# A change to a kernel

A Trainium2 kernel in raw Bass. Each change is traced through the code before it is run; then its result is given, and at the end why.

## The inputs

From the reference program:

~~~python
D_MODEL = 1024
BATCH = 1
SEQ = 512
DEPTH = 1
HEAD_DIM = 64
N_ATTN_HEADS = 8
N_KV_GROUPS = 2
HEADS_PER_GROUP = N_ATTN_HEADS // N_KV_GROUPS
ATTN_WIDTH = N_ATTN_HEADS * HEAD_DIM
CONV_WIDTH = D_MODEL - ATTN_WIDTH
KV_WIDTH = N_KV_GROUPS * HEAD_DIM
N_BRANCH = 3
CMP_BLOCK = 32
CMP_STRIDE = 16
CMP_HIDDEN = 4 * HEAD_DIM
SEL_BLOCK = 64
SEL_TOPK = 16
WINDOW = 512
Q_BLOCK = 128
CONV_K = 3
D_FF = 4 * D_MODEL
IN_WIDTH = ATTN_WIDTH + 6 * KV_WIDTH + N_BRANCH * N_ATTN_HEADS + 3 * CONV_WIDTH
EPS = 1e-6
NEG = -1e30
FORCE_BONUS = 1e4
CHUNK = 64
N_MOD = 6
M_HEADS = 4
M_QK_DIM = 128
M_V_DIM = 256
M_QK_WIDTH = M_HEADS * M_QK_DIM
M_V_WIDTH = M_HEADS * M_V_DIM
CONV_WIDTH_2 = 4
A_HEADS = 8
Q_LORA = 384
KV_LORA = 256
QK_NOPE = 128
QK_ROPE = 64
V_HEAD = 128
A_V_WIDTH = A_HEADS * V_HEAD
ROPE_THETA = 10000.0
N_BRANCHES = 2
IN_SIZES = (M_QK_WIDTH, M_QK_WIDTH, M_V_WIDTH, M_V_WIDTH, M_HEADS, M_HEADS,
            Q_LORA, KV_LORA, QK_ROPE, N_BRANCHES * D_MODEL)
def setup_inputs(seed=0):
    out = dict(first_inputs(seed))
    for name, value in second_inputs(seed + 1).items():
        if name != "x":
            out[name + "_2"] = value
    return out
def setup_inputs(seed=0):
    import zlib
    import numpy as np
    out = dict(_drawn_inputs(seed))
    spreads = {}
    factors = {'g_q': 7.37,
     'g_k': 8.0,
     'b_cmp1': 8.0,
     'b_cmp2': 7.417,
     'g_out': 3.832,
     'g_ffn_norm': 3.667,
     'mod_b_2': 4.92,
     'norm1_g_2': 8.0,
     'conv_w_2': 2.841,
     'conv_b_2': 200.0,
     'igate_b_2': 200.0,
     'fgate_b_2': 7.639,
     'q_norm_g_2': 8.0,
     'kv_norm_g_2': 8.0,
     'w_uq_2': 4.741,
     'norm2_g_2': 7.352,
     'b_group_2': 7.872,
     'b_router_2': 26.764,
     'final_norm_g_2': 21.048}
    for name, (base, spread) in spreads.items():
        noise = np.random.default_rng([zlib.crc32(name.encode()), seed]).standard_normal(out[name].shape)
        drawn = base * np.exp(spread * noise) if base else spread * noise
        out[name] = __import__('jax').numpy.asarray(drawn.astype(out[name].dtype))
    for name, factor in factors.items():
        out[name] = (out[name] * factor).astype(out[name].dtype)
    return out
~~~

## The kernel

This version passes the check below. Parts that the changes do not touch are left out, as marked.

~~~python
from contextlib import ExitStack
import concourse.bass as bass
import numpy as np
from concourse import mybir
F32 = mybir.dt.float32
F32R = mybir.dt.float32r
I32 = mybir.dt.int32
ALU = mybir.AluOpType
ACT = mybir.ActivationFunctionType
AX = mybir.AxisListType
P = 128
T = 512
D = 1024
NT = T // P
# ... lines 15 to 46 left out
def mixer_pieces():
    return ([("qk", j) for j in range(4)] + [("om", j) for j in range(4)] + [("vm", j) for j in range(4)]
            + [("c3", j) for j in range(3)]
            + [(n, j) for j in range(4) for n in ("gm", "bm")]
            + [("qn", 0), ("qn", 1), ("qr",), ("va",), ("kn",)]
            + [(n, j) for j in range(4) for n in ("ga", "ba")]
            + [("wout", j) for j in range(4)])
def split_pieces():
    return first_pieces() + ffn_pieces() + mixer_pieces()
def all_pieces():
    out = list(first_pieces())
    for i, p in enumerate(ffn_pieces()):
        out.append(p)
        if i < MOD_PIECES:
            out.append(("mod", i))
    return out + mixer_pieces()
def columns(fields):
    at, out = 0, {}
    for name, n in fields:
        out[name] = (at, at + n)
        at += n
    out["_"] = (0, at)
    return out
PAR = columns([("g_mix", 8), ("g_ffn", 8), ("g_out", 8), ("g_q", 1), ("g_k", 3), ("b_cmp1", 4), ("pe", 32),
               ("conv_w", 12), ("w_cmp2", 256), ("b_cmp2", 128), ("c", 8), ("mod_b", 48)])
PAR2 = columns([("g_1", 8), ("g_2", 8), ("conv_w2", 32), ("conv_b2", 8), ("g_cq", 3), ("g_ckv", 2), ("b_if", 8), ("b_gr", 36)])
TAB3 = columns([("dec", 32), ("iota", NBLK), ("thr", 8), ("tok", 2 * NT), ("iota_r", BS), ("iota_b", NBLK + 2), ("final_g", D)])
TAB3_N = TAB3["final_g"][0]
SMW = columns([("gl", KT * 24)])
SMW2 = columns([("if", KT * 8), ("gr", KT * 36)])
TAB2 = columns([("cos", NT * 32), ("sin", NT * 32), ("causal", T), ("chunk", T)])
CON = columns([("ident", P), ("tri", P), ("one", 1), ("mhalf", 1)])
BIAS = columns([("alibi", NH * T), ("cmpb", NT * NH * 32), ("cmpm", NT * 32)])
CMP_STEPS = {0: (("cmpk", 0), ("cmpv", 0)), 4: (("cmpkT", 0),), 8: (("cS", 0), ("cS", 1)), 12: (("cP", 0), ("cP", 1)),
             16: (("cO", 0), ("cO", 1)), 20: (("cO", 2), ("cO", 3))}
def plan_groups():
    g = [("h0", f, "v") for f in range(KT)]
    g += [("gl", 0, "a")]
    for n in ("kcvc", "ksvs", "kwvw"):
        g += [(n, t, "a") for t in range(2)]
        g += [("glT", 0, "a")] if n == "kcvc" else []
    g += [("cT", c, "v") for c in range(4)]
    g += [(("q", j), t, "a") for j in range(2) for t in range(2)]
    g += [("cmp1", 0, "v"), ("kT", 0, "v"), ("kT", 1, "v"), ("cmp1", 1, "v"), ("kT", 2, "v"), ("kT", 3, "v")]
    g += [("cmp1", 2, "v"), ("cmpT", 0, "v"), ("cmp1", 3, "v"), ("cmpT", 1, "v")]
    g += [("qT", h, "v") for h in range(NH)]
    for n in range(12):
        g += [(w, i, "v") for w, i in CMP_STEPS.get(4 * n, ())]
        i, k = divmod(n, 6)
        g += [(("hc", "cg", "bg")[k // 2], 2 * i + k % 2, "a" if k < 2 else "v")]
    g += [("csq", 0, "v")]
    g += [("aT", f, "v") for f in range(4)]
    g += [("wo", i, "v") for i in range(16)]
    g += [("h1", f, "v") for f in range(KT)]
    m = 0
    for r in range(FQ):
        for j in range(4):
            g += [("up", (r * 4 + j) * 2 + f, "a") for f in range(2)]
            if m < MOD_PIECES:
                g += [("mod", m, "v")]
                m += 1
        for j in range(4):
            g += [("down", (r * 4 + j) * 2 + t, "v") for t in range(2)]
            if m < MOD_PIECES:
                g += [("mod", m, "v")]
                m += 1
    g += [("h2", f, "v") for f in range(KT)]
    g += [("if", 0, "v")]
    g += [("qk", f, "a") for f in range(2)]
    g += [("ifT", 0, "v"), ("lb", 0, "v")]
    g += [("qk", f, "a") for f in range(2, 8)]
    g += [("om", t, "a") for t in range(8)]
    g += [("cum", 0, "v")]
    g += [("crow", h, "v") for h in range(MH)]
    g += [("vm", t, "a") for t in range(8)]
    g += [("c3", t, "a") for t in range(6)]
    g += [("yT", f, "v") for f in range(KT)]
    for j in range(4):
        g += [("gm", 2 * j + f, "a") for f in range(2)]
        g += [("bm", 2 * j + f, "v") for f in range(2)]
    g += [("cT2", f, "v") for f in range(5)]
# ... lines 128 to 137 stand in the diff
        g += [("ba", 2 * j + f, "v") for f in range(2)]
    g += [("g1r", i, "a") for i in range(2)]
    g += [("g2r", i, "a") for i in range(2)]
    g += [("wout", i, "v") for i in range(8)]
    g += [("xT", n, "v" if n in (5, 7) else "a") for n in range(2 * NT)]
    g += [("gr", 0, "v"), ("grT", 0, "v")]
    g += [("cnt", 0, "v"), ("rank", 0, "v"), ("pstart", 0, "v"), ("slots", 0, "v")]
    return g
GROUPS = plan_groups()
GIDX = {(w, i): n for n, (w, i, _) in enumerate(GROUPS)}
GRING = 3
def last_groups():
    out = {}
    for p in first_pieces() + ffn_pieces() + [("mod", m) for m in range(MOD_PIECES)] + mixer_pieces():
        k = p[0]
        if k in ("kcvc", "ksvs", "kwvw"):
            out[p] = GIDX[k, 1]
        elif k == "q":
            out[p] = GIDX[p, 1]
        elif k == "cmp":
            out[p] = GIDX["cmp1", 2 * p[1] + p[2]]
        elif k in ("hc", "cg", "bg"):
            out[p] = GIDX[k, 2 * p[1] + 1]
        elif k == "wo":
            out[p] = GIDX[k, 4 * p[1] + 3]
        elif k == "mod":
            out[p] = GIDX[p]
        elif k in ("om", "vm", "c3", "gm", "bm", "ga", "ba", "wout"):
            out[p] = GIDX[k, 2 * p[1] + 1]
        elif k == "qk":
            out[p] = GIDX[k, 2 * p[1] + 1]
        elif k == "qn":
            out[p] = GIDX[k, 4 * p[1] + 3]
        elif k in ("qr", "kn", "va"):
            out[p] = GIDX[k, 3 if k == "qr" else 7]
        else:
            out[p] = GIDX[k, 2 * (4 * p[1] + p[2]) + 1]
    return out
LAST = last_groups()
def freed_count(n):
    e = GROUPS[n][2]
    return e, sum(1 for x in GROUPS[:n + 1] if x[2] == e)
def build(nc, x, wp, par_d, con_d, smw_d, bias_d, par2_d, smw2_d, tab2_d, tab3_d, wexp, out):
    with ExitStack() as ctx:
        def sb(name, n, dt=F32):
            return ctx.enter_context(nc.sbuf_tensor(name, [P, n], dt))
        sems = {}
        def S(name):
            if name not in sems:
                sems[name] = ctx.enter_context(nc.semaphore(name))
            return sems[name]
        X = sb("X", NT * D)
        raw = sb("raw", 2 * PIECE)
        par = sb("par", PAR["_"][1])
        con = sb("con", CON["_"][1])
        smh, sml = sb("smh", SMW2["_"][1], F32R), sb("sml", SMW2["_"][1], F32R)
        st = sb("st", 384)
        with ExitStack() as early:
            early.enter_context(nc.sbuf_tensor("below_keys", [P, 12416], F32))
            keys = early.enter_context(nc.sbuf_tensor("keys", [P, 4096], F32R))
        with ExitStack() as late:
            late.enter_context(nc.sbuf_tensor("below_route", [P, 13824], F32))
            route = late.enter_context(nc.sbuf_tensor("route", [P, 258], F32R))
        arena = sb("arena", 18560)
        with ExitStack() as dense:
            def part(name, n, dt=F32R):
                return dense.enter_context(nc.sbuf_tensor(name, [P, n], dt))
            wh, wl = part("wh", 2 * PIECE), part("wl", 2 * PIECE)
            Hh, Hl = part("Hh", KT * T), part("Hl", KT * T)
            Yh, Yl = part("Yh", KT * T), part("Yl", KT * T)
        dn_w = [sb(f"dn_w{i}", PIECE) for i in range(4)]
        gu_h, gu_l, gu_y, gu_z = (sb(n, 2 * PIECE) for n in ("gu_h", "gu_l", "gu_y", "gu_z"))
        smw = arena[:, 0:SMW["_"][1]]
        smw2 = arena[:, 0:SMW2["_"][1]]
        x_spill = nc.dram_tensor("x_spill", (P, NT * D), F32).ap()
# ... lines 213 to 336 left out
        va = Xv
        Ch, Cl = Yhv, Ylv
# ... lines 339 to 399 left out
        def wait_group(eng, what, i):
            eng.wait_ge(S("group_filled"), GIDX[what, i] + 1)
            return G[GIDX[what, i] % GRING]
        def free_group(ins, what, i):
            ins.then_inc(S("bank_freed_" + GROUPS[GIDX[what, i]][2]), 1)
        def wait_freed(eng, what, i):
            e, n = freed_count(GIDX[what, i])
            eng.wait_ge(S("bank_freed_" + e), n)
        def wait_used(eng, p):
            eng.wait_ge(S("group_filled"), LAST[p] + 1)
        def split_slot(s):
            a = (s % 2) * PIECE
            return slice(a, a + PIECE)
# ... lines 413 to 444 left out
        def _(sp):
# ... lines 446 to 454 left out
            for n, p in enumerate(ORDER):
# ... lines 456 to 481 left out
                if p == ("qr",):
# ... lines 483 to 485 left out
                if p == ("va",):
# ... lines 487 to 545 left out
        def _(pool):
# ... lines 547 to 551 left out
            def low(p):
                s = SPL[p]
                pool.wait_ge(S("high_split"), s + 1)
                whole, high, low_ = wait_raw(pool, p), wh[:, split_slot(s)].bitcast(F32), wl[:, split_slot(s)]
                for q in range(4):
                    part = slice(q * (PIECE // 4), (q + 1) * (PIECE // 4))
                    ins = pool.tensor_tensor(low_[:, part], whole[:, part], high[:, part], ALU.subtract)
# ... lines 559 to 657 left out
        def _(act):
# ... lines 659 to 664 left out
            def high(s):
                if s >= len(sp_list):
                    return
                if s >= 2:
                    wait_used(act, sp_list[s - 2])
                act.activation(wh[:, split_slot(s)], wait_raw(act, sp_list[s]), ACT.Copy).then_inc(S("high_split"), 1)
# ... lines 671 to 678 left out
            def norm_rows(n, dst, factor):
                act.wait_ge(S("rstd_x"), n + 1)
                for t in (1, 2):
                    act.activation(dst[:, t, :], Xv[:, t, :], ACT.Copy, scale=factor[:, t:t + 1]).then_inc(S("rows_normed"), 1)
            def transposed_high(what, n, dst, scale):
                for f in range(n):
                    b = wait_group(act, what, f)
                    act.activation(dst[:, f, :], b[:, :], ACT.Copy, scale=scale[:, f:f + 1]).then_inc(S(what + "_high"), 1)
# ... lines 687 to 691 left out
            act.activation(smh[:, 0:SMW["_"][1]], smw, ACT.Copy).then_inc(S("smh_done"), 1)
            high(0)
            act.wait_ge(S("par_loaded"), 16)
            transposed_high("h0", KT, Hhv, cols(par, PAR, "g_mix"))
            high(1)
            b = wait_group(act, "gl", 0)
            free_group(act.activation(gl_rows, b[0:24, :], ACT.Copy), "gl", 0)
            for s, what in enumerate(("kcvc", "ksvs", "kwvw")):
                if s:
                    high(s + 1)
                for t in range(2):
                    b = wait_group(act, what, t)
                    bv = b[:, :].rearrange("p (t n) -> p t n", t=2)
                    if s == 0:
                        ins = act.activation(Zk[:, 2 * t:2 * t + 2, 0:256], bv, ACT.Copy)
                    else:
                        act.activation(Zk[:, 2 * t:2 * t + 2, 128 + s * 128:256 + s * 128], bv[:, :, 0:128], ACT.Copy)
                        ins = act.activation(Zv[:, 2 * t:2 * t + 2, s - 1, :], bv[:, :, 128:256], ACT.Copy)
                    free_group(ins, what, t)
                if s == 0:
                    b = wait_group(act, "glT", 0)
                    own(act.activation(gates, b[:, 0:96].rearrange("p (t n) -> p t n", t=NT), ACT.Tanh, scale=0.5))
                    free_group(act.activation(gates, gates, ACT.Copy, scale=0.5, bias=0.5), "glT", 0)
            for j in range(2):
                high(4 + j)
                if j == 0:
                    wait_freed(act, "cT", 3)
                    for cc in range(2):
                        ins = act.activation(Yh[:, 0:1984].rearrange("p (c k g i) -> p c k g i", c=2, k=16, g=2)[:, cc],
                                             AR(14464, 1984).rearrange("p (c g k i) -> p c k g i", c=2, g=2, k=16)[:, cc], ACT.Copy)
                    ins.then_inc(S("blk_high"), 1)
                for t in range(2):
                    b = wait_group(act, ("q", j), t)
                    free_group(act.activation(Zq[:, 2 * t:2 * t + 2, j * 256:(j + 1) * 256], b[:, :].rearrange("p (t n) -> p t n", t=2), ACT.Copy), ("q", j), t)
            def keys_high(c4):
                b = wait_group(act, "kT", c4)
                act.activation(kTh[:, c4, :], b[:, :], ACT.Copy, scale=cols(par, PAR, "g_k")[:, 1 + c4 // 2:2 + c4 // 2]).then_inc(S("heads_high"), 1)
            def queries_high(h):
                b = wait_group(act, "qT", h)
                act.activation(qs(h), b[:, :], ACT.Copy, scale=gq).then_inc(S("heads_high"), 1)
            own(act.activation(gq, cols(par, PAR, "g_q"), ACT.Copy, scale=0.125))
            high(6)
            for c4 in range(2):
                keys_high(c4)
            high(7)
            for c4 in range(2, 4):
                keys_high(c4)
            high(8)
            high(9)
# ... lines 741 to 751 left out
            for t in range(len(units) + 3):
                if t % 8 == 0 and t < 48:
                    high(10 + t // 8)
                if t < len(units):
                    unit(t)
                if t == 4:
                    b = wait_group(act, "cmpkT", 0)
                    act.activation(kcTh, b[:, 0:64].rearrange("p (g i) -> p g i", g=2), ACT.Copy, scale=cols(par, PAR, "g_k")[:, 0:1]).then_inc(S("heads_high"), 1)
# ... lines 760 to 762 left out
                if t % 4 == 3 and t < 48 and (t // 4) % 6 < 2:
# ... lines 764 to 768 left out
                    free_group(act.activation(ctmp_h[:, f % 2, :], b[:, :], ACT.Copy), "hc", f)
                if t in (52, 54, 56, 58):
# ... lines 771 to 774 left out
                    act.activation(Yhv[:, 4 + f, :], conv[:, f, :], ACT.Copy, scale=cols(par, PAR, "g_out")[:, 4 + f:5 + f]).then_inc(S("conv_high"), 1)
# ... lines 776 to 781 left out
            high(16)
            transposed_high("aT", 4, Yhv, cols(par, PAR, "g_out"))
            high(17)
            high(18)
            high(19)
# ... lines 787 to 790 left out
            for r in range(FQ):
                for j in range(4):
                    high(s)
# ... lines 794 to 804 left out
                for j in range(4):
                    high(s)
# ... lines 807 to 812 left out
            act.activation(smh[:, 0:SMW2["gr"][0]], smw2[:, 0:SMW2["gr"][0]], ACT.Copy).then_inc(S("smh_done"), 1)
# ... lines 814 to 817 left out
            for i in range(8):
                if i % 2 == 0:
                    high(s)
                    s += 1
                b = wait_group(act, "qk", i)
                if i == 0:
                    act.wait_ge(S("xpad_zeroed"), 1)
                if i >= 2:
                    act.wait_ge(S("conv2_done"), i - 1)
                free_group(act.activation(xpad[:, i % 2, 3:515], b[:, :], ACT.Copy), "qk", i)
                if i >= 1:
                    act.wait_ge(S("conv2_done"), i)
                    act.activation(cth[:, (i - 1) % 2, :], cacc[:, (i - 1) % 2, :], ACT.Tanh, scale=0.5).then_inc(S("conv2_tanh"), 1)
            high(s)
            s += 1
            act.wait_ge(S("conv2_done"), 8)
            act.activation(cth[:, 1, :], cacc[:, 1, :], ACT.Tanh, scale=0.5).then_inc(S("conv2_tanh"), 1)
            act.wait_ge(S("fabs_ready"), 1)
            own(act.activation(flog, fabs, ACT.Exp, scale=-1.0))
            act.activation(flog, flog, ACT.Ln, bias=1.0).then_inc(S("flog_ready"), 1)
            for j in range(4):
                if j:
                    high(s)
                    s += 1
                for tp in range(2):
                    b = wait_group(act, "om", 2 * j + tp)
                    free_group(act.activation(To[:, 2 * tp:2 * tp + 2, j * PC:(j + 1) * PC], b[:, :].rearrange("p (t n) -> p t n", t=2), ACT.Tanh, scale=0.5), "om", 2 * j + tp)
            act.wait_ge(S("x_spilled"), 16)
            for j in range(4):
                high(s)
                s += 1
                for tp in range(2):
                    b = wait_group(act, "vm", 2 * j + tp)
                    free_group(act.activation(vm[:, 2 * tp:2 * tp + 2, j * PC:(j + 1) * PC], b[:, :].rearrange("p (t n) -> p t n", t=2), ACT.Copy), "vm", 2 * j + tp)
            def munit(u):
                h, q = munits[u]
                nk = (q + 1) * P
                act.wait_ge(S("decay_biased"), u + 1)
                act.activation(Eb[:, u % 2, 0:nk], Eb[:, u % 2, 0:nk], ACT.Exp, scale=-1.0, bias=nm[:, u:u + 1]).then_inc(S("decay_ready"), 1)
                act.activation(emn[:, u:u + 1], Bc[:, q, h:h + 1], ACT.Exp, scale=-1.0, bias=nm[:, u:u + 1]).then_inc(S("floor_ready"), 1)
            for t in range(len(munits) + 3):
                if t % 6 == 0 and t < 18:
                    high(s)
                    s += 1
                if t < len(munits):
                    munit(t)
                if t % 3 == 2 and t < 18:
                    i = t // 3
                    j, tp = divmod(i, 2)
                    b = wait_group(act, "c3", i)
                    free_group(act.activation(c3[:, 2 * tp:2 * tp + 2, j * PC:(j + 1) * PC], b[:, :].rearrange("p (t n) -> p t n", t=2), ACT.Copy), "c3", i)
            wait_freed(act, "c3", 5)
            for t in range(NT):
                own(act.activation(Eb[:, 0, 0:CQ], c3[:, t, 0:CQ], ACT.Square, accum_out=ssc[:, t:t + 1]))
                own(act.activation(Eb[:, 0, 0:CKV], c3[:, t, CQ:CQ + CKV], ACT.Square, accum_out=ssc[:, 4 + t:5 + t]))
            act.activation(ssc_done, mhalf, ACT.Copy).then_inc(S("ss_c"), 1)
            for f in range(KT):
                b = wait_group(act, "yT", f)
                act.activation(Yhv[:, f, :], b[:, :], ACT.Copy, scale=0.5).then_inc(S("yT_high"), 1)
            for j in range(4):
                high(s)
                s += 1
                for f in range(2):
                    i = 2 * j + f
                    b = wait_group(act, "gm", i)
                    if i >= 2:
                        wait_freed(act, "bm", i - 2)
                    free_group(act.activation(tg[:, f, :], b[:, :], ACT.Tanh, scale=0.5), "gm", i)
                high(s)
                s += 1
            for f in range(5):
                b = wait_group(act, "cT2", f)
                act.activation(Ch[:, f, :], b[:, :], ACT.Copy, scale=cols(par, PAR2, "g_cq")[:, f:f + 1] if f < 3 else cols(par, PAR2, "g_ckv")[:, f - 3:f - 2]).then_inc(S("cT2_high"), 1)
            for j in range(2):
                high(s)
                s += 1
                for h in range(4 * j, 4 * j + 4):
                    b = wait_group(act, "qn", h)
# ... lines 896 to 911 stand in the diff
                act.wait_ge(S("score_biased"), A0 + u + 1)
# ... lines 913 to 918 stand in the diff
                    q = (t - 11) // 8
                    for i in range(2):
                        b = wait_group(act, "yaT", 2 * q + i)
                        act.activation(Yhv[:, 4 * i:4 * i + 4, q * P:(q + 1) * P], b[:, :].rearrange("p (f n) -> p f n", f=4), ACT.Copy).then_inc(S("yaT_high"), 1)
            for j in range(4):
                high(s)
                s += 1
                for f in range(2):
                    i = 2 * j + f
                    b = wait_group(act, "ga", i)
                    if i >= 2:
                        wait_freed(act, "ba", i - 2)
                    free_group(act.activation(tga[:, f, :], b[:, :], ACT.Tanh, scale=0.5), "ga", i)
                high(s)
                s += 1
            for f in range(KT):
                act.wait_ge(S("merged_done"), f + 1)
                act.activation(Hhv[:, f, :], merged[:, f, :], ACT.Copy).then_inc(S("merged_high"), 1)
            for i in range(2):
                b = wait_group(act, "g1r", i)
                free_group(act.activation(g1row[:, i * 512:(i + 1) * 512], b[:, :], ACT.Copy, scale=0.5), "g1r", i)
            for i in range(2):
                b = wait_group(act, "g2r", i)
                r = slice(BS * i, BS * i + BS)
                free_group(act.activation(g2row[r, :], b[r, :], ACT.Copy, scale=0.5), "g2r", i)
            while s < len(sp_list):
                high(s)
                s += 1
            def turned(n):
                t, half = divmod(n, 2)
                b = wait_group(act, "xT", n)
                free_group(act.activation(xT[:, 4 * half:4 * half + 4, t * P:(t + 1) * P], b[:, :].rearrange("p (f n) -> p f n", f=4), ACT.Copy), "xT", n)
            wait_freed(act, "wout", 6)
            for t in range(2):
                act.activation(xn[:, t, :], Xv[:, t, :], ACT.Square, accum_out=ss2[:, t:t + 1])
            for n in range(5):
                turned(n)
            act.activation(xn[:, 2, :], Xv[:, 2, :], ACT.Square, accum_out=ss2[:, 2:3]).then_inc(S("ss_x"), 1)
            turned(6)
            act.wait_ge(S("rstd_x"), 4)
            for t in range(NT):
                act.activation(xn[:, t, :], Xv[:, t, :], ACT.Copy, scale=rstd2[:, t:t + 1]).then_inc(S("rows_normed"), 1)
            act.wait_ge(S("group_shifted"), 1)
            act.activation(gex, gsh, ACT.Exp).then_inc(S("group_exp"), 1)
            act.wait_ge(S("second_ready"), 1)
            act.activation(e2, m2, ACT.Exp).then_inc(S("second_exp"), 1)
            def turned_copy(b):
                act.wait_ge(S("act_turned"), b + 1)
                if b >= 2:
                    act.wait_ge(S("y_ready"), b - 1)
                act.activation(actf[:, b % 2, :], AB[b % 2][:, 0:2 * BS], ACT.Copy).then_inc(S("act_copied"), 1)
            for b in range(NE):
                if b >= 1:
                    turned_copy(b - 1)
                act.wait_ge(S("up_ready"), b + 1)
                if b >= 2:
                    act.wait_ge(S("tanh_free"), b - 1)
                act.activation(tanhg[:, b % 2, :], GU[b % 2][0:BS, 0:256], ACT.Tanh, scale=0.5).then_inc(S("tanh_ready"), 1)
            turned_copy(NE - 1)
            act.wait_ge(S("bexp_ready"), 1)
            blocks = act.value_load(nblk_i[0:1, :], min_val=0, max_val=OVER)
            with act.Fori(0, OVER // WS) as i:
                for v in range(WS):
                    b, u = NE + WS * i + v, v % 2
                    with act.If(WS * i + v < blocks):
                        act.wait_ge(S("up_ready"), b + 1)
                        act.wait_ge(S("tanh_free"), b - 1)
                        act.activation(tanhg[:, u, :], GU[u][0:BS, 0:256], ACT.Tanh, scale=0.5).then_inc(S("tanh_ready"), 1)
                        act.wait_ge(S("act_turned"), b + 1)
                        act.wait_ge(S("y_ready"), b - 1)
                        act.activation(actf[:, u, :], AB[u][:, 0:2 * BS], ACT.Copy).then_inc(S("act_copied"), 1)
            for t in range(NT):
                act.wait_ge(S("x_final"), t + 1)
                act.activation(r12[:, t, 0, :], Xv[:, t, :], ACT.Square, accum_out=ssf[:, t:t + 1]).then_inc(S("ss_f"), 1)
        @block.vector
        def _(dve):
# ... lines 995 to 1011 left out
            def transposed_low(what, n, dst, high, scale):
                for f in range(n):
                    b = wait_group(dve, what, f)
                    dve.wait_ge(S(what + "_high"), f + 1)
                    free_group(dve.scalar_tensor_tensor(dst[:, f, :], b[:, :], scale[:, f:f + 1], high[:, f, :].bitcast(F32),
# ... lines 1017 to 1033 left out
            for c4 in range(4):
                b = wait_group(dve, "cT", c4)
                for half in range(2):
                    r = slice(64 * half, 64 * half + 64)
                    for a in range(2):
                        src = b[r, 16 * a:16 * a + 496].rearrange("p (i s) -> p s i", s=16)[:, half:16:2, :]
# ... lines 1040 to 1072 left out
            def cmp_first(i):
                b = wait_group(dve, "cmp1", i)
                half = cpre[:, (i // 2) * 256:(i // 2 + 1) * 256]
                if i % 2 == 0:
                    free_group(dve.tensor_copy(half, b[0:62, 0:256]), "cmp1", i)
                else:
                    free_group(dve.tensor_tensor(half, half, b[0:62, 0:256], ALU.add), "cmp1", i)
# ... lines 1080 to 1422 left out
            for f in range(5):
# ... lines 1424 to 1426 left out
                free_group(dve.scalar_tensor_tensor(Cl[:, f, :], b[:, :], sc, Ch[:, f, :].bitcast(F32), ALU.mult, ALU.subtract), "cT2", f)
# ... lines 1428 to 1442 left out
            for t in range(NT):
                b = wait_group(dve, "qr", t)
# ... lines 1445 to 1448 left out
                if t:
                    wait_freed(dve, "qr", t - 1)
                ins = rope(dst[:, :, 0:32], dst[:, :, 32:64], bx[:, :, 0:32], bx[:, :, 32:64], cs, sn, rt[:, 0], rt[:, 1])
                free_group(ins, "qr", t)
# ... lines 1453 to 1546 left out
            for h, bank in enumerate((SA[0], b)):
                tt = slice(2 - 2 * h, 4 - 2 * h)
# ... lines 1549 to 1669 left out
        def _(pe):
# ... lines 1671 to 1681 left out
            def weights(p):
                s = SPL[p]
                pe.wait_ge(S("low_split"), s + 1)
                return wh[:, split_slot(s)], wl[:, split_slot(s)]
            def split3(out, lhs, rhs, first, last):
                (ah, al), (bh, bl) = lhs, rhs
                pe.matmul(out, ah, bh, start=first, stop=False)
                pe.matmul(out, ah, bl, start=False, stop=False)
                return pe.matmul(out, al, bh, start=False, stop=last)
            def rows(what, p, act=None, kts=range(KT), names=None, ready=None):
                h, l = act or (Hhv, Hlv)
                a, b = (w.rearrange("p (k n) -> p k n", n=PC) for w in weights(p))
                for tp in range(2):
                    bank = group(what, names[tp] if names else tp)
                    for j in range(2):
                        t = 2 * tp + j
                        for k in kts:
                            if ready is not None and tp == j == 0:
                                pe.wait_ge(S("ffn_sq"), ready + k + 1)
                            ins = split3(bank[:, j * PC:(j + 1) * PC], (h[:, k, t * P:(t + 1) * P], l[:, k, t * P:(t + 1) * P]),
# ... lines 1702 to 1713 left out
            def narrow(what, lo, n, source):
                bank = group(what, 0)
                a, b = (w[:, lo:lo + KT * n].rearrange("p (k n) -> p k n", k=KT) for w in (smh, sml))
                for k in range(KT):
                    wait_freed(pe, source, k)
                    ins = split3(bank[0:n, :], (a[:, k, :], b[:, k, :]), (Hhv[:, k, :], Hlv[:, k, :]), k == 0, k == KT - 1)
# ... lines 1720 to 1736 left out
            def cmp_first(i):
                a, b = (w.rearrange("p (k n) -> p k n", n=PC) for w in weights(("cmp", i // 2, i % 2)))
                bank = group("cmp1", i)
                for k in range(KT):
                    kk = KT * (i % 2) + k
                    ins = split3(bank[0:62, 0:PC], (blkh[:, i // 2, kk, :], blkl[:, i // 2, kk, :]), (a[:, k, :], b[:, k, :]), k == 0, k == KT - 1)
# ... lines 1743 to 1838 left out
            def conv_quarter(t):
# ... lines 1840 to 1844 left out
                a, b = (w.rearrange("p (k n) -> p k n", n=PC) for w in weights((name, i)))
                if part == 0:
                    bank = group(name, 2 * i + f)
                for k in range(2 * part, 2 * part + 2):
                    ins = split3(bank[:, :], (a[:, k, f * P:(f + 1) * P], b[:, k, f * P:(f + 1) * P]), (Hhv[:, k, :], Hlv[:, k, :]),
# ... lines 1850 to 1873 left out
            for n in range(4):
                a, b = (w.rearrange("p (k n) -> p k n", n=PC) for w in weights(("wo", n)))
                for tp in range(2):
                    for part in range(2):
                        bank = group("wo", 4 * n + 2 * tp + part)
                        for j in range(2):
                            t = 2 * tp + j
                            for k in range(4 * part, 4 * part + 4):
                                ins = split3(bank[:, j * PC:(j + 1) * PC], (Yhv[:, k, t * P:(t + 1) * P], Ylv[:, k, t * P:(t + 1) * P]),
# ... lines 1883 to 1894 left out
            for r in range(FQ):
                for j in range(4):
                    a, b = (w.rearrange("p (k n) -> p k n", n=PC) for w in weights(("up", r, j)))
                    for f in range(2):
                        bank = group("up", (r * 4 + j) * 2 + f)
                        for k in range(KT):
                            if r == j == f == 0:
                                wait_freed(pe, "h1", k)
                            ins = split3(bank[:, :], (a[:, k, f * P:(f + 1) * P], b[:, k, f * P:(f + 1) * P]), (Hhv[:, k, :], Hlv[:, k, :]),
# ... lines 1904 to 1918 left out
            def features(what, p, i0, ng=2, act=None, kts=range(KT), ncols=PC):
                h, l = act or (Hhv, Hlv)
                n = len(kts)
                a, b = (w[:, 0:n * ncols].rearrange("p (k n) -> p k n", n=ncols) for w in weights(p))
                for f in range(ng):
                    bank = group(what, i0 + f)
                    for kk, k in enumerate(kts):
                        ins = split3(bank[:, :], (a[:, kk, f * P:(f + 1) * P], b[:, kk, f * P:(f + 1) * P]), (h[:, k, :], l[:, k, :]),
# ... lines 1927 to 1940 left out
            pe.wait_ge(S("lf_ready"), 1)
            tri = cols(con, CON, "tri")
            bank = group("cum", 0)
            for t in range(NT):
                for k in range(t + 1):
                    ins = pe.matmul(bank[:, 4 * t:4 * t + 4], tri if k == t else one.to_broadcast([P, P]), lf[:, k, :], start=k == 0, stop=k == t)
            filled(ins)
            pe.wait_ge(S("c_ready"), 1)
            for h in range(MH):
                bank = group("crow", h)
                for t in range(NT):
                    ins = pe.matmul(bank[:, t * P:(t + 1) * P], cc_[:, t, h:h + 1].to_broadcast([P, P]), ident, start=True, stop=True)
                filled(ins)
            for j in range(4):
                rows("vm", ("vm", j), names=[2 * j, 2 * j + 1])
            wait_freed(pe, "vm", 7)
            pe.wait_ge(S("qk_done"), 8)
            def mscores(u):
                h, q = munits[u]
                nk = (q + 1) * P
                pe.wait_ge(S("score_biased"), M0 + u - 1)
                pe.matmul(SA[u % 2][:, 0:nk], qkT[:, h, q * P:(q + 1) * P], qkT[:, MH + h, 0:nk], start=True, stop=True).then_inc(S("scores_ready"), 1)
            def mturned(u):
                h, q = munits[u]
                pe.wait_ge(S("score_biased"), M0 + u + 1)
                pe.wait_ge(S("pt_copied"), M0 + u - 1)
                for k in range(q + 1):
                    ins = pe.transpose(PB[u % 2][:, k * P:(k + 1) * P], SP2[:, u % 2, k * P:(k + 1) * P], ident)
                ins.then_inc(S("probs_transposed"), 1)
            def mvalues(u):
                h, q = munits[u]
                pe.wait_ge(S("pt_copied"), M0 + u + 1)
                if u == 0:
                    pe.wait_ge(S("out_freed"), 8)
                if u:
                    pe.wait_ge(S("m_out"), u)
                for k in range(q + 1):
                    ins = pe.matmul(OB[:, 0:MV], PT2[:, u % 2, k * P:(k + 1) * P], vm[:, k, h * MV:(h + 1) * MV],
                                    start=k == 0, stop=k == q)
                ins.then_inc(S("values_summed"), 1)
            def c3_third(t):
                nonlocal bank
                i, part = divmod(t, 3)
                j, tp = divmod(i, 2)
                a, b = (w.rearrange("p (k n) -> p k n", n=PC) for w in weights(("c3", j)))
                if part == 0:
                    bank = group("c3", i)
                steps = [(jj, k) for jj in range(2) for k in range(KT)]
                for jj, k in steps[(0, 6, 11)[part]:(6, 11, 16)[part]]:
                    tt = 2 * tp + jj
                    ins = split3(bank[:, jj * PC:(jj + 1) * PC], (Hhv[:, k, tt * P:(tt + 1) * P], Hlv[:, k, tt * P:(tt + 1) * P]),
                                 (a[:, k, :], b[:, k, :]), k == 0, k == KT - 1)
                if part == 2:
                    filled(ins)
            for t in range(len(munits) + 3):
                if t < len(munits):
                    mscores(t)
                if t < 18:
                    c3_third(t)
                if 0 <= t - 1 < len(munits):
                    mturned(t - 1)
                if 0 <= t - 2 < len(munits):
                    mvalues(t - 2)
            pe.wait_ge(S("m_out"), len(munits))
            for f in range(KT):
                transposes("yT", f, [To[:, t, f * P:(f + 1) * P] for t in range(NT)])
            wait_freed(pe, "yT", KT - 1)
            for j in range(4):
                features("gm", ("gm", j), 2 * j)
                features("bm", ("bm", j), 2 * j, act=(Yhv, Ylv))
            pe.wait_ge(S("kr_normed"), 1)
            for f in range(5):
                transposes("cT2", f, [c3[:, t, f * P:(f + 1) * P] for t in range(NT)])
            wait_freed(pe, "cT2", 4)
            for j in range(2):
# ... lines 2016 to 2039 stand in the diff
            def ascores(u):
                q, h = aunits[u]
                nk = (q + 1) * P
                r = slice(64 * (h % 2), 64 * (h % 2) + 64)
                pe.wait_ge(S("score_biased"), A0 + u - 1)
                pe.matmul(SA[u % 2][:, 0:nk], qn[:, h, q * P:(q + 1) * P], kn[:, h, 0:nk], start=True, stop=False)
                pe.matmul(SA[u % 2][:, 0:nk], qrT[r, h // 2, q * P:(q + 1) * P], krT[r, 0:nk], start=False, stop=True).then_inc(S("scores_ready"), 1)
            def aturned(u):
                q, h = aunits[u]
                pe.wait_ge(S("probs_ready"), M0 + u + 1)
                pe.wait_ge(S("pt_copied"), A0 + u - 1)
                for k in range(q + 1):
                    ins = pe.transpose(PB[u % 2][:, k * P:(k + 1) * P], SP3[:, u % 2, k * P:(k + 1) * P], ident)
                ins.then_inc(S("probs_transposed"), 1)
# ... lines 2054 to 2059 stand in the diff
                    ins = pe.matmul(OB[:, 0:P], PT3[:, u % 2, k * P:(k + 1) * P], va[:, k, h * P:(h + 1) * P],
                                    start=k == 0, stop=k == q)
                ins.then_inc(S("values_summed"), 1)
            for t in range(len(aunits) + 4):
                if t < len(aunits):
                    ascores(t)
                if 0 <= t - 1 < len(aunits):
                    aturned(t - 1)
                if t >= 11 and (t - 11) % 8 == 0:
                    q = (t - 11) // 8
                    pe.wait_ge(S("a_out"), 8 * q + 8)
                    for i in range(2):
                        transposes("yaT", 2 * q + i, [ya[:, (4 * i + f) * P:(4 * i + f + 1) * P] for f in range(4)])
                if 0 <= t - 2 < len(aunits):
                    avalues(t - 2)
            wait_freed(pe, "yaT", 7)
            for j in range(4):
                features("ga", ("ga", j), 2 * j)
                features("ba", ("ba", j), 2 * j, act=(Yhv, Ylv))
            for i in range(2):
                bank = group("g1r", i)
                for k in range(4):
                    ins = pe.matmul(bank[:, k * P:(k + 1) * P], modv[:, 2, 4 * i + k:4 * i + k + 1].to_broadcast([P, P]), ident, start=True, stop=True)
                filled(ins)
            for i in range(2):
                bank = group("g2r", i)
                for k in range(4):
                    ins = pe.matmul(bank[:, k * P:(k + 1) * P], modv[:, 5, 4 * i + k:4 * i + k + 1].to_broadcast([P, P]), ident, start=True, stop=True)
                filled(ins)
            pe.wait_ge(S("merged_low"), KT)
            for j in range(4):
                rows("wout", ("wout", j), names=[2 * j, 2 * j + 1])
            def token_turned(t):
                for half in range(2):
                    transposes("xT", 2 * t + half, [Xv[:, t, (4 * half + f) * P:(4 * half + f + 1) * P] for f in range(4)])
            wait_freed(pe, "wout", 6)
            token_turned(0)
            token_turned(1)
            wait_freed(pe, "wout", 7)
            token_turned(2)
            token_turned(3)
            for n in (5, 6, 7):
                wait_freed(pe, "xT", n)
            bank = group("gr", 0)
            for k in range(KT):
                for j in range(2):
                    ins = pe.matmul(bank[64 * j:64 * j + 36, 0:256], wgr[:, k, :], xT[:, k, 256 * j:256 * j + 256], start=k == 0, stop=k == KT - 1)
            filled(ins)
            wait_freed(pe, "gr", 0)
            bank = group("grT", 0)
            for t in range(NT):
                r = slice(64 * (t // 2), 64 * (t // 2) + 36)
                dst = (bank, SA[0])[t // 2]
                ins = pe.transpose(dst[:, t * 36:(t + 1) * 36], gr_rows[r, (t % 2) * P:(t % 2 + 1) * P], ident[r, r])
            filled(ins)
            pe.wait_ge(S("assigned"), 1)
            bank = group("cnt", 0)
            for t in range(NT):
                ins = pe.matmul(bank[0:32, 0:2], Aa[:, t, :], one_r, start=t == 0, stop=t == NT - 1)
            filled(ins)
            bank = group("rank", 0)
            for t in range(NT):
                for k in range(t + 1):
                    ins = pe.matmul(bank[:, 32 * t:32 * t + 32], tri_r if k == t else one_r[:, 0:1].to_broadcast([P, P]), Aa[:, k, :], start=k == 0, stop=k == t)
            filled(ins)
            pe.wait_ge(S("nb_ready"), 1)
            bank = group("pstart", 0)
            pe.matmul(bank[:, 0:32], nbc[0:32, :].to_broadcast([32, P]), triex[0:32, :], start=True, stop=True)
            pe.matmul(bank[0:32, 32:33], tri[0:32, 0:32], nbc[0:32, :], start=True, stop=True)
            ins = pe.matmul(bank[:, 33:34], one[0:32, :].to_broadcast([32, P]), nbc[0:32, :], start=True, stop=True)
            filled(ins)
            pe.wait_ge(S("places_ready"), 1)
            bank = group("slots", 0)
            for c in range(8):
                for u in range(2):
                    ins = pe.matmul(bank[BS * u:BS * u + BS, 0:NBLK + 2], place[:, c, :], block_tok[:, c, :], start=c == 0, stop=c == 7)
# ... lines 2136 to 2145 left out
            def down(b, u, s):
                wd = wdn[s].rearrange("p (k n) -> p k n", k=2)
                for k in range(2):
                    for half in range(2):
                        ins = pe.matmul(YB[u][BS * half:BS * half + BS, :], actf[:, u, k * BS:(k + 1) * BS], wd[:, k, half * 512:(half + 1) * 512],
# ... lines 2151 to 2225 left out
def _piece(inp, p):
# ... lines 2227 to 2258 left out
    if k == "qr":
# ... lines 2260 to 2322 left out
~~~

## The check

Each version is built for the chip and then run in the instruction-level simulator with its race detector on. The run must end, and the outputs must be finite and agree with the reference within bounds. A version can fail by a data race, a semaphore race, a deadlock, NaN or inf, wrong values, a read of memory that it has not written, or a refusal by the build. The simulator fills memory that was never written with NaN and refuses most reads of bytes that still belong to an earlier tile. The race detector takes semaphore waits and drains, with what follows from them, as order. Queue order serves between TensorE's matmuls and transposes, except in the row-tile case below; on another engine it does not order a compute instruction's write after an earlier compute instruction's read, whatever the distance. It also counts as data races, when nothing orders them, two engines on one PSUM bank and 32-partition quadrant, reads included; two matmuls from different row tiles of one tiling mode into one bank and quadrant; and two Pool instructions in which different Q7 cores both read or both write the same 16 partitions, the cores being counted from each operand's start partition. A wait on an engine's compute instruction covers its earlier compute instructions. Most reads of SBUF or PSUM bytes last written under another tensor's name are refused, padding included.

## Change 1, to the kernel above

~~~diff
--- before.py
+++ after.py
@@ -128,10 +128,11 @@
     g += [("qn", h, "a") for h in range(AH)]
     g += [("krT", 0, "v")]
     for t in range(NT):
-        g += [("qr", t, "v")]
-    g += [("va", i, "a") for i in range(8)]
+        g += [("qr", t, "v"), ("va", t, "a")]
+    g += [("va", i, "a") for i in (4, 5)]
     g += [("qrT", t, "v") for t in range(NT)]
     g += [("kn", h, "a") for h in range(AH)]
+    g += [("va", i, "a") for i in (6, 7)]
     g += [("yaT", i, "v") for i in range(8)]
     for j in range(4):
         g += [("ga", 2 * j + f, "a") for f in range(2)]
@@ -896,16 +897,20 @@
                     free_group(act.activation(qn[:, h, :], b[:, :], ACT.Copy), "qn", h)
             high(s)
             s += 1
+            def value_rows(i):
+                b = wait_group(act, "va", i)
+                free_group(act.activation(va[:, i // 2, (i % 2) * 512:(i % 2 + 1) * 512], b[:, :], ACT.Copy), "va", i)
+            for i in range(3):
+                value_rows(i)
             high(s)
             s += 1
-            for i in range(8):
-                b = wait_group(act, "va", i)
-                free_group(act.activation(va[:, i // 2, (i % 2) * 512:(i % 2 + 1) * 512], b[:, :], ACT.Copy), "va", i)
-            high(s)
-            s += 1
+            for i in range(3, 6):
+                value_rows(i)
             for h in range(AH):
                 b = wait_group(act, "kn", h)
                 free_group(act.activation(kn[:, h, :], b[:, :], ACT.Copy), "kn", h)
+            for i in range(6, 8):
+                value_rows(i)
             def aunit(u):
                 q, h = aunits[u]
                 nk = (q + 1) * P
@@ -913,6 +918,9 @@
                 act.activation(SP3[:, u % 2, 0:nk], SP3[:, u % 2, 0:nk], ACT.Exp, scale=-1.0, bias=nmax2[:, u % 2:u % 2 + 1],
                                accum_out=rsum2[:, (q % 2) * 8 + h:(q % 2) * 8 + h + 1]).then_inc(S("probs_ready"), 1)
             for t in range(len(aunits) + 4):
+                if t == 8:
+                    high(s)
+                    s += 1
                 if t < len(aunits):
                     aunit(t)
                 if t >= 11 and (t - 11) % 8 == 0:
@@ -2016,24 +2024,34 @@
                 features("qn", ("qn", j), 4 * j, ng=4, act=(Ch, Cl), kts=range(3), ncols=512)
             pe.wait_ge(S("kr_turned"), 1)
             transposes("krT", 0, [kr2[:, t].rearrange("p u n -> p (u n)") for t in range(NT)])
-            a, b = (w[:, 0:1536].rearrange("p (k n) -> p k n", n=512) for w in weights(("qr",)))
-            for t in range(NT):
+            def rope_rows(t, w):
                 bank = group("qr", t)
                 for k in range(3):
-                    ins = split3(bank[:, :], (Ch[:, k, t * P:(t + 1) * P], Cl[:, k, t * P:(t + 1) * P]), (a[:, k, :], b[:, k, :]), k == 0, k == 2)
+                    ins = split3(bank[:, :], (Ch[:, k, t * P:(t + 1) * P], Cl[:, k, t * P:(t + 1) * P]), (w[0][:, k, :], w[1][:, k, :]), k == 0, k == 2)
                 filled(ins)
-            a, b = (w.rearrange("p (k n) -> p k n", n=1024) for w in weights(("va",)))
-            for i in range(8):
+            def value_rows(i, w):
                 t, half = divmod(i, 2)
+                cols_ = slice(half * 512, (half + 1) * 512)
                 bank = group("va", i)
                 for k in range(2):
                     ins = split3(bank[:, :], (Ch[:, 3 + k, t * P:(t + 1) * P], Cl[:, 3 + k, t * P:(t + 1) * P]),
-                                 (a[:, k, half * 512:(half + 1) * 512], b[:, k, half * 512:(half + 1) * 512]), k == 0, k == 1)
+                                 (w[0][:, k, cols_], w[1][:, k, cols_]), k == 0, k == 1)
                 filled(ins)
+            wr = [w[:, 0:1536].rearrange("p (k n) -> p k n", n=512) for w in weights(("qr",))]
+            rope_rows(0, wr)
+            wv = [w.rearrange("p (k n) -> p k n", n=1024) for w in weights(("va",))]
+            value_rows(0, wv)
+            for t in range(1, NT):
+                rope_rows(t, wr)
+                value_rows(t, wv)
+            for i in (4, 5):
+                value_rows(i, wv)
             for t in range(NT):
                 wait_freed(pe, "qr", t)
                 transposes("qrT", t, [qrr[:, t, c * P:(c + 1) * P] for c in range(4)])
             features("kn", ("kn",), 0, ng=8, act=(Ch, Cl), kts=range(3, 5), ncols=1024)
+            for i in (6, 7):
+                value_rows(i, wv)
             wait_freed(pe, "kn", 7)
             wait_freed(pe, "qrT", 3)
             wait_freed(pe, "krT", 0)
@@ -2054,6 +2072,8 @@
             def avalues(u):
                 q, h = aunits[u]
                 pe.wait_ge(S("pt_copied"), A0 + u + 1)
+                if u == 0:
+                    wait_freed(pe, "va", 7)
                 if u:
                     pe.wait_ge(S("a_out"), u)
                 for k in range(q + 1):
~~~

### Trace

1. Hunks in the order of the diff:
 - `plan_groups`: the new order is krT, qr0, va0, qr1, va1, qr2, va2, qr3, va3, va4, va5, qrT0-3, kn0-7, va6, va7, yaT. Ring banks, `GIDX`, `LAST` and freed counts shift.
 - ACT rows: `value_rows` 0-2, one `high`, rows 3-5, kn, rows 6-7. The `high` after the old va loop is removed.
 - ACT attention loop: `high(s)` at `t == 8`.
 - PE: `rope_rows` and `value_rows` interleaved over `wh`/`wl`, with va6 and va7 after kn.
 - PE `avalues`: at u == 0, `wait_freed(pe, "va", 7)`.

2. Does each engine follow the new plan? PE issues qr0, va0, then (qr1, va1), (qr2, va2), (qr3, va3), then va4, va5, qrT0-3, kn0-7, va6, va7. This equals the plan. On ACT the "a" groups are freed as va0-2, va3-5, kn0-7, va6-7, which is the plan's "a" order. On DVE the "v" groups keep their order krT, qr0-3, qrT0-3. `freed_count` counts per engine, so each count still names the right group. Closed.

3. Which piece does each `high` split? `high(19)` precedes the FFN. Nineteen first pieces (3+2+4+6+4) make index 19 the first FFN piece, so ACT is one piece ahead there. The line setting `s` next is left out, but one call per FFN piece keeps that lead, and qk0 is then already split when the qk loop starts. From that loop on, the old calls are 5+3+4+3+8+2+3 = 28. These split qk1 through ga0, since the mixer has 28 pieces through kn. In the qn loop, j=0 splits qn1 and j=1 splits qr. The next call splits va, the call after rows 0-2 splits kn, and the call at t=8 splits ga0. The total is unchanged, so the ga loop still starts with ba0.

4. Is va's weight available before va0? `high(va)` precedes `value_rows(0)` on ACT and waits for qn1's last group, qn7, and for va's raw piece. PE's `weights(("va",))` then waits `low_split`. ACT does not hold that split behind any va row. Closed on the ACT side. The SP branches at `if p == ("qr",)` and `if p == ("va",)` have their bodies left out; a wait there on a late qr group would matter, but none is printed.

5. Ring of three, by hand, where each group needs the one three before it:
 - qr0 needs qn6, va0 needs qn7, qr1 needs krT.
 - va1 needs qr0, qr2 needs va0, va2 needs qr1.
 - qr3 needs va1, va3 needs qr2, va4 needs va2, va5 needs qr3.
 - qrT0 needs va3, qrT1 needs va4, qrT2 needs va5, qrT3 needs qrT0.
 - kn0 needs qrT1, va6 needs kn5, va7 needs kn6, yaT0 needs kn7, yaT1 needs va6, yaT2 needs va7.

 Could ACT block at `high(kn)`? It waits `LAST[("qr",)]`, the fill of qr3. That needs va1 freed, and ACT has already freed va0-2. So qr3 fills, ACT continues with va3, and qrT0 follows. DVE's `wait_freed(dve, "qr", t - 1)` is on its own earlier groups. No cycle.

6. Are weight slots overwritten early? kn takes qr's slot. The last read of qr's slot is in qr3, and `high(kn)` waits for it. va's slot is read until va7. Its successor ga0 is split at t=8 after `wait_used` on `LAST[("va",)]`, that is `GIDX["va", 7]`, now after kn7 in the plan. The low half is written by Pool after `high_split`, which is ordered behind that ACT wait. ba0 takes kn's slot and waits for kn7. Closed.

7. Is `va` written over live bytes now that it is written sooner? `va = Xv`, and va is 4 × 1024 columns, all of X. The write of va0 waits for its bank, which follows krT's transposes and `kr_turned` on PE. Earlier DVE and PE work is thereby ordered. What does DVE still use? It uses krT, the qr tables and `rt`. Formerly va0 needed only qr1 freed and va2 needed qr3 freed, so a scratch `rt` lying in the columns of X that va2 writes (1024 to 1535) would have been safe before and not now, since va2 needs only qr1 freed. The placement of `rt` is left out. The causal table stands in the same `TAB2` as cos and sin, but its address is not printed either. `qrr` cannot lie in X, because the old va rows were written before the qrT transposes. No fault is shown.

8. Are the late matmuls' inputs intact? va6 and va7 read `Ch`/`Cl`, which are `Yhv`/`Ylv`. The next printed ACT writer of `Yhv` is yaT, after a yaT group fills behind them on PE. The completion of a later matmul covers earlier ones, as the Trainium skill's tensor-engine page states that MATMULs complete in program order. Closed.

9. Does attention read `va` after all of it is written? Formerly the wait for kn7 covered va, because kn was freed after va. That cover is gone for rows 6 and 7. `avalues(0)` now has `wait_freed(pe, "va", 7)`, which counts every "a" group through va7. Later units follow it on the PE queue. For q=0 to 2 va[:, 3] is not even read. ACT frees va7 before `aunit(0)`, so the wait is satisfiable. The missing cover is replaced.

10. Does the split at t=8 hang? By then ACT has passed `aunit(7)`, so PE has issued va7 long before, and `wait_used` passes. PE does not need ga0 until the loop ends. Pool would wait at `low(ga0)` until t=8. If Pool owed units 0-7 something after that call, the engines would lock. Pool's calls are left out. The visible chain (scores, bias, Exp, transposes, copy-out) involves PE and ACT and PSUM readers, and the Trainium skill's PSUM page says GpSimd cannot touch PSUM, so the score reads and `pt_copied` cannot be Pool's. No printed dependency closes a cycle.

11. Banks and operands. `bank` is local in both new PE helpers. `wr` has two views of [P, 3, 512] and `wv` two of [P, 2, 1024], the same views as before. Each output is 512 fp32, one bank, with `first` at k=0 and `last` at k=2 or k=1. Groups never share an open bank, since each fills its own ring bank before the next begins. For the qr and va groups, ACT and DVE read a ring bank in turn, each behind the other's free and PE's refill. No new operand form appears.

12. Weighing. The plan, frees, slots and waits agree on every printed line. The riskiest new access is attention's read of va rows 6 and 7, closed by `wait_freed(pe, "va", 7)`. The residual risk sits in the left-out SP branches, Pool's order around ga0 and the placement of `rt`; a hang would be the likelier fault there. The forecast is a pass.

Verdict before the run: it passes the check (chance of passing: 77 in 100).

### Result

The version passed the check. It also gave the right result on a Trainium2 chip.

## Why change 1 passed

A near version deadlocked:

~~~text
DeadlockException: Deadlock detected!
simulate(): machine quiescent with 40 timeline(s) still parked — deadlock:
  core 0 I-1134: parked on SemWait { wait: SyncWait { sync_type: semaphore, id: 163, ant_name: Some("high_split"), wait_mode: sem_ge_imm, wait_value: Some(79), wait_reg: None }, receive_overhead_ns: 8 }
  core 0 I-13536: parked on SemWait { wait: SyncWait { sync_type: semaphore, id: 188, ant_name: Some("bank_freed_a"), wait_mode: sem_ge_imm, wait_value: Some(95), wait_reg: None }, receive_overhead_ns: 29 }
~~~

From that version to this one:

~~~diff
--- before.py
+++ after.py
@@ -898,6 +898,4 @@
             high(s)
             s += 1
-            high(s)
-            s += 1
             def value_rows(i):
                 b = wait_group(act, "va", i)
@@ -921,4 +919,7 @@
                                accum_out=rsum2[:, (q % 2) * 8 + h:(q % 2) * 8 + h + 1]).then_inc(S("probs_ready"), 1)
             for t in range(len(aunits) + 4):
+                if t == 8:
+                    high(s)
+                    s += 1
                 if t < len(aunits):
                     aunit(t)
~~~

The riskiest place is the split of `kn`. `high` first runs `wait_used(act, sp_list[s - 2])`; for `kn` that is the fill of `qr` 3. In the interleaved plan with `GRING = 3`, `qr` 2 takes `va` 0's bank and `qr` 3 takes `va` 1's. ACT frees both, so it must copy those rows before it splits `kn`. Here `for i in range(3): value_rows(i)` stands between the two `high(s)` calls, so `qr` 3 can fill.

The near version had an extra `high(s)` before `def value_rows(i)`, so ACT asked for `kn` before any value row. The "a" groups number 94 through `qn` 7 (with `FQ` taken as 4, which both counts fit), so `bank_freed_a` 95 is the freeing of `va` 0, for which PE waits before `qr` 2. With 19 first, 32 FFN and 27 mixer pieces before it, `kn` has index 78, and `high_split` 79 is likely Pool's `low` waiting for it. ACT waits for `qr` 3, PE for ACT.

There the call after rows 0-2 would split `ga0` and wait for `va` 7, which ACT's later copies must first allow (not run). The call at `t == 8` comes after them.

The deciding rule comes from the code; the message confirms it.

The trace in hindsight. Step 5 decided the case: it asks "Could ACT block at `high(kn)`?" and closes with `va` 0-2 already freed, which is what the near version lacks. Its ring list recounts correctly, as do step 3's 28 calls. Steps 6, 9 and 10 also close the later split and the lost cover of `kn` 7.

Step 3 rests on the left-out start of `s`, step 4 on the left-out SP branches, step 7 on the unprinted place of `rt`, and step 10 on Pool's left-out calls. The pass settles these doubts for the simulator; the separate right result on the chip is one outcome, not a proof of ordering.

To carry over. When groups freed by one engine are interleaved into a short bank ring, check each weight split on that engine: the last group its slot wait names must be able to fill without any bank that engine has yet to free.
